# A change to a kernel

A Trainium2 kernel in raw Bass for eight cores. Each change is traced through the code before it is run; then its result is given, and at the end why.

## The inputs

From the reference program:

~~~python
D_MODEL = 1024
BATCH = 16
SEQ = 2048
DEPTH = 1
N_MOD = 9
D_FF = 2816
EPS = 1e-6
ATT_GROUPS = ((128, 1), (512, 4), (2048, 16))
ATT_HEADS_PER_GROUP = 4
ATT_HEADS = ATT_HEADS_PER_GROUP * len(ATT_GROUPS)
ATT_HEAD_DIM = 64
ATT_WIDTH = ATT_HEADS * ATT_HEAD_DIM
ATT_OUT_WIDTH = ATT_HEADS_PER_GROUP * ATT_HEAD_DIM
ALIBI_MAX = 8.0
GLA_HEADS = 4
GLA_KEY_DIM = D_MODEL // 2
GLA_VAL_DIM = D_MODEL
GLA_DK = GLA_KEY_DIM // GLA_HEADS
GLA_DV = GLA_VAL_DIM // GLA_HEADS
GLA_GATE_RANK = 16
GLA_TAU = 16.0
GLA_CHUNK = 64
IN_SPLITS = (ATT_WIDTH, ATT_WIDTH, ATT_WIDTH, GLA_KEY_DIM, GLA_KEY_DIM, GLA_VAL_DIM, GLA_VAL_DIM, GLA_GATE_RANK, D_MODEL, D_MODEL)
IN_WIDTH = sum(IN_SPLITS)
kernel_name = 'hybrid_dilated_attn_gla_macaron_adaln'
def setup_inputs(seed: int = 0) -> dict:
    key = jax.random.key(seed)
    ks = jax.random.split(key, 22)
    f32 = jnp.float32
    def nrm(k, shape, fan_in, scale=1.0):
        return jax.random.normal(k, shape, f32) * (scale * fan_in ** -0.5)
    def gain(k, shape):
        return 1.0 + 0.05 * jax.random.normal(k, shape, f32)
    return {
        'x': jax.random.normal(ks[0], (BATCH, SEQ, D_MODEL), f32),
        'c': jax.random.normal(ks[1], (BATCH, D_MODEL), f32),
        'w_mod': nrm(ks[2], (DEPTH, D_MODEL, N_MOD * D_MODEL), D_MODEL, 0.2),
        'b_mod': 0.01 * jax.random.normal(ks[3], (DEPTH, N_MOD * D_MODEL), f32),
        'g_ffn1': gain(ks[4], (DEPTH, D_MODEL)),
        'ffn1_w1': nrm(ks[5], (DEPTH, D_MODEL, D_FF), D_MODEL),
        'ffn1_w3': nrm(ks[6], (DEPTH, D_MODEL, D_FF), D_MODEL),
        'ffn1_w2': nrm(ks[7], (DEPTH, D_FF, D_MODEL), D_FF),
        'g_mix': gain(ks[8], (DEPTH, D_MODEL)),
        'w_in': nrm(ks[9], (DEPTH, D_MODEL, IN_WIDTH), D_MODEL),
        'q_norm_g': gain(ks[10], (DEPTH, ATT_HEAD_DIM)),
        'k_norm_g': gain(ks[11], (DEPTH, ATT_HEAD_DIM)),
        'gla_gate_up': nrm(ks[12], (DEPTH, GLA_GATE_RANK, GLA_KEY_DIM), GLA_GATE_RANK),
        'gla_gate_bias': 0.1 * jax.random.normal(ks[13], (DEPTH, GLA_KEY_DIM), f32),
        'gla_out_norm_g': gain(ks[14], (DEPTH, GLA_DV)),
        'w_branch_att': nrm(ks[15], (DEPTH, ATT_OUT_WIDTH, D_MODEL), ATT_OUT_WIDTH),
        'w_branch_gla': nrm(ks[16], (DEPTH, GLA_VAL_DIM, D_MODEL), GLA_VAL_DIM),
        'w_out': nrm(ks[17], (DEPTH, D_MODEL, D_MODEL), D_MODEL),
        'g_ffn2': gain(ks[18], (DEPTH, D_MODEL)),
        'ffn2_w1': nrm(ks[19], (DEPTH, D_MODEL, D_FF), D_MODEL),
        'ffn2_w3': nrm(ks[20], (DEPTH, D_MODEL, D_FF), D_MODEL),
        'ffn2_w2': nrm(ks[21], (DEPTH, D_FF, D_MODEL), D_FF),
    }
~~~

## The kernel

This version passes the check below. Parts that the changes do not touch are left out, as marked.

~~~python
import math
from contextlib import ExitStack
import numpy as np
import concourse.bass as bass
import concourse.mybir as mybir
from concourse.bass_utils import run_bass_kernel_spmd
F32 = mybir.dt.float32
BF16 = mybir.dt.bfloat16
AF = mybir.ActivationFunctionType
ALU = mybir.AluOpType
P = 128
S = 2048
D = 1024
DC = 8
NTS = 4
TS = 512
FF = 2816
NB = 2
EPS = 1e-6
DIL = (1, 4, 16)
OFF_AQ, OFF_AK, OFF_AV = 0, 768, 1536
OFF_GQ, OFF_GK, OFF_GV, OFF_GR, OFF_GD, OFF_GA, OFF_GG = 2304, 2816, 3328, 4352, 5376, 5392, 6416
IN_W = 7440
SLOPES = [2.0 ** (-8.0 * (i + 1) / 12.0) for i in range(12)]
C_ID, C_STEP, C_CAUS = 0, 128, 512
C_TOT = 640
ROUNDS = ((0, 8), (8, 8), (16, 6))
STAGES = tuple((ch, gi) for ch in range(2) for gi in (2, 1, 0))
NSTG = 2
NWB = 4
FINAL = [False]
class Signal:
    def __init__(self, sem, table):
        self.sem, self.table, self.n = sem, table, 0
    def add(self, *key):
        self.n += 1
        self.table[key] = self.n
        return self.sem
    def same(self, *key):
        self.table[key] = self.n
    def __call__(self, *key):
        return self.sem, self.table[key] if FINAL[0] else 1
class Landing:
    def __init__(self, sem, table):
        self.sem, self.table, self.n = sem, table, 0
    def add(self, *key):
        self.n += 16
        self.table[key] = self.n
        return self.sem
    def __call__(self, *key):
        return self.sem, self.table[key] if FINAL[0] else 16
class Waiter:
    def __init__(self, eng):
        self.eng, self.seen = eng, {}
    def wait_ge(self, sem, n):
        if n > 0 and self.seen.get(sem.name, 0) < n:
            self.seen[sem.name] = n
            self.eng.wait_ge(sem, n)
class Psum:
    def __init__(self, psum, psum16, rings, drained, where):
        self.f32, self.bf16, self.rings, self.drained = psum, psum16, rings, drained
        self.turn = {k: 0 for k in rings}
        self.holder = {}
        self.where = where
    def take(self, *key, ring=None):
        ring = self.rings[ring or key[0]]
        group = ring[1]
        bank = ring[0][self.turn.setdefault(group, 0) % len(ring[0])]
        self.turn[group] += 1
        old = self.holder.get(bank)
        self.holder[bank] = key
        self.where[key] = bank
        gone = self.drained[old[0]](*old[1:]) if old else (None, 0)
        return self.at(*key), gone
    def at(self, *key):
        b = self.where.get(key, 0)
        return self.f32[:, b * TS:(b + 1) * TS]
    def at16(self, *key):
        b = self.where.get(key, 0)
        return self.bf16[:, b * 2 * TS:(b + 1) * 2 * TS]
class Weights:
    def __init__(self, plan):
        self.plan = plan
        self.order, self.index, self.last = [], {}, {}
    def ask(self, key, kind):
        if key not in self.index:
            self.index[key] = len(self.order)
            self.order.append((key, kind))
        return self.plan["slot"][key] if FINAL[0] else 0
    def done(self, key, job, n):
        self.last[key] = (job, n)
    def settle(self, first):
        slot, before, cast_at, load_at = {}, {}, [], []
        holder, i, floor = {}, 0, 0
        for k, (key, kind) in enumerate(self.order):
            if kind == "wb":
                slot[key] = i % NWB
                place = ("wb", i % NWB)
                i += 1
            else:
                slot[key] = key[-1]
                place = ("w2", key[-1])
            old = holder.get(place)
            holder[place] = key
            before[key] = self.last[old][0] if old else ("mod", 4 + slot[key])
            if kind == "w2" and key[1] == 2 and key[3] == 0:
                before[key] = ("wo", key[2], 1, 1, 7)
            floor = max(floor, self.last[old][1] + 1 if old else first[0])
            cast_at.append(floor)
            load_at.append(max(cast_at[k - NSTG] if k >= NSTG else 0, first[min(k // 2, 2)]))
        self.plan.update(slot=slot, before=before, cast_at=cast_at, load_at=load_at, order=self.order)
def uses(dil, n, nn=1):
    if dil == 16:
        return list(range(NTS))
    if dil == 4:
        return list(range(n, n + nn))
    return sorted(set((n + i) // 4 for i in range(nn)))
def toks(dil, r, n, cnt=P):
    st0 = r + dil * P * n
    return slice(st0, st0 + dil * (cnt - 1) + 1, dil)
def steps_of(gi):
    dil = DIL[gi]
    nb = S // dil // P
    if nb == 1:
        return [[(r0 + a, 0, 1, a * P) for a in range(4)] for r0 in range(0, dil, 4)]
    return [[(r, n, 2, 0), (r, n + 1, 1 if n + 2 == nb else 2, 256)] for r in range(dil) for n in range(0, nb, 2)]
def timetable():
    T = []
    MM = 0.2156
    def at(t, *unit):
        T.append((t, len(T), unit))
    clock = [0.0]
    def pe(d, *unit):
        at(clock[0], *unit)
        clock[0] += d
    def norm_units(l, b, tt, t, uset_at=0):
        at(t + 0.8, "nsq", l, b, tt)
        at(t + 2.4, "nmul", l, b, tt)
        at(t + 6.5, "turn", l, b, tt)
        if tt % 4 == 3:
            at(uset_at + 7.2 if uset_at else t + 7.2, "uset", l, b, tt // 4)
# ... lines 142 to 146 left out
        def back(n=1):
            for _ in range(n):
                if bg:
                    u_ = bg.pop(0)
                    if u_[0] == "mod":
                        at(clock[0] + 0.3, "mset", u_[1])
                    pe(0.45 if u_[0] == "mod" else 0.1, *u_)
# ... lines 154 to 192 left out
    def attention(b):
        def dense(st):
            out = []
            for quarters in ((0, 1, 2), (3,)):
                for nm in "qk":
                    for ts in quarters:
                        out.append(("qk", b, st, nm, ts))
            for vq in range(4):
                out.append(("v", b, st, vq))
            return out
        t0 = clock[0]
        at(t0, "ones", b)
        for st in range(-1, 6):
            n = 0 if st < 0 else len(steps_of(STAGES[st][1]))
            dn = dense(st + 1) if st < 5 else [("gd", b, ts) for ts in range(NTS)] + gla_dense(b, 0)
            core = n * 2.9
            length = (22.9 if st < 5 else 9.0) + core
            length = max(length, n * 3.9)
            for i, un in enumerate(dn):
                t = t0 + (i + 0.3) * length / len(dn)
                at(t, *un)
                if un[0] == "qk":
                    at(t + 3.2, "sum", *un[1:])
            if b == 0 and 0 <= st < 4:
                for i in range(3):
                    t = t0 + (i + 0.5) * length / 3
                    at(t, "mod", 24 + 3 * st + i)
                    at(t + 0.05, "mset", 24 + 3 * st + i)
            if b == 0 and st == 4:
                at(t0 + 5, "modA", 2)
                at(t0 + 5, "modG", 2)
            if st == 5:
                gates(b, 0, t0 + 2.3 * length / len(dn))
            if n:
                for m in range(n):
                    t = t0 + (m + 0.2) * length / n
                    at(t, "sc", b, st, m)
                    at(t + 0.9, "ex", b, st, m)
                    at(t + 4.6, "pv", b, st, m)
            if st in (2, 5):
                for ts in range(NTS):
                    at(t0 + length + 4.2 + 0.1 * ts, "afin", b, st // 3, ts)
            t0 += length
        clock[0] = t0
    def gla_dense(b, s):
        return [("gq", b, s), ("gk", b, s), ("gv", b, s, 0), ("gv", b, s, 1)]
    def gates(b, s, t):
        at(t, "gt", b, s)
        at(t + 3.6, "gt2", b, s)
    def gla(b):
        t0 = clock[0]
        L = 10.2
        for s in range(16):
            if s < 15:
                dn = gla_dense(b, s + 1)
                gates(b, s + 1, t0 - (2.6 if s else 0.5))
                if s == 0:
                    dn = dn[2:] + dn[:2]
            else:
                dn = [("gr", b, 0, ts, dv) for ts in range(2) for dv in range(2)]
            for i, un in enumerate(dn):
                at(t0 + 1.5 + i * L / 5, *un)
            at(t0 + 0.1, "c1", b, s)
            at(t0 + 3.3, "c2", b, s, 0)
            at(t0 + 4.9, "c2", b, s, 1)
            at(t0 + 6.2, "c3", b, s, 0)
            at(t0 + 8.1, "c3", b, s, 1)
            at(t0 + 9.0, "c3n", b, s)
            at(t0 + 12.5, "c4", b, s)
            t0 += L
        rest = [("gr", b, hh, ts, dv) for hh in range(4) for ts in range(NTS) for dv in range(2)][4:]
        for un in rest:
            at(t0, *un)
            t0 += 1.75
        clock[0] = t0
    def merge(b):
        for th in range(2):
            for dp in range(4):
                for j in range(2):
                    for t2 in range(2):
                        pe(10 * MM, "ma", b, th, dp, j, t2)
                for j in range(2):
                    for t2 in range(2):
                        pe(16 * MM, "mb", b, th, dp, j, t2)
# ... lines 277 to 288 left out
        t0 = -36 + 3.8 * t if t < 8 else 32 + 4 * (t - 8)
# ... lines 290 to 302 left out
    T.sort(key=lambda x: (x[0], x[1]))
    return [x[2] for x in T]
def emit(nc, first):
    def din(name, shape):
        return nc.dram_tensor(name, list(shape), F32, kind="ExternalInput").ap()
# ... lines 308 to 325 left out
    y = nc.dram_tensor("y", [NB, S, D], F32, kind="ExternalOutput").ap()
    U = timetable()
# ... lines 328 to 332 left out
    def sb(name, shape, dt):
        return es.enter_context(nc.sbuf_tensor(name, list(shape), dt))
    with es:
        h = sb("h", [P, 16, D], F32)
        u = sb("u", [P, DC, S], BF16)
        KB = 512
        arena = sb("arena", [P, 56 * KB], BF16)
        stg = [sb(f"stg{i}", [P, 2048], F32) for i in range(NSTG)]
        wbs = [sb(f"wb{i}", [P, 2048], BF16) for i in range(NWB)]
        xs = [sb(f"xs{i}", [P, D], BF16) for i in range(4)]
        t32 = [sb(f"t32_{i}", [P, TS], F32) for i in range(4)]
        t16 = [sb(f"t16_{i}", [P, TS], BF16) for i in range(4)]
# ... lines 345 to 360 left out
        psum = es.enter_context(nc.psum_tensor("ps", [P, 8 * TS], F32))
# ... lines 362 to 366 left out
        ev = {n: Signal(es.enter_context(nc.semaphore(f"s_{n}")), tables.setdefault(n, {})) for n in names}
        landed = {n: Landing(es.enter_context(nc.semaphore(f"d_{n}")), tables.setdefault("d" + n, {}))
# ... lines 369 to 384 left out
        ALL = (0, 1, 2, 3, 4, 5, 6, 7)
        LO, HI = (0, 1, 2, 3), (4, 5, 6, 7)
# ... lines 387 to 393 left out
        ps = Psum(psum, psum16, rings, drained, first.setdefault("banks", {}))
        wt = Weights(first.setdefault("plan", {}))
# ... lines 396 to 400 left out
        oss = tiny[:, 16:24].rearrange("p (a c) -> p a c", a=2)
# ... lines 402 to 411 left out
        ident = t32[2][:, 0:P]
        def ar(k0, k1):
            return arena[:, k0 * KB:k1 * KB]
        gbuf = ar(0, 32).rearrange("p (f t) -> p f t", f=8)
        w2buf = ar(32, 48).rearrange("p (f d) -> p f d", f=8)
        acc = ar(0, 16).bitcast(F32).rearrange("p (j t) -> p j t", j=2)
        va = [ar(16 + 6 * i, 22 + 6 * i).rearrange("p (b f) -> p b f", b=16) for i in range(2)]
# ... lines 419 to 424 left out
        gv = [ar(36 + 2 * i, 38 + 2 * i).rearrange("p (c f) -> p c f", c=4) for i in range(2)]
        Sbf = ar(40, 43).rearrange("p (c f) -> p c f", c=6)
        T_ = [ar(43 + i, 44 + i).bitcast(F32) for i in range(2)]
        kt = ar(45, 46).rearrange("p (c f) -> p c f", c=4)
        on = ar(46, 48).rearrange("p (c f) -> p c f", c=4)
        am = [sc[:, i, :].rearrange("p (c f) -> p c f", c=4) for i in range(2)]
        merged = ar(32, 48).rearrange("p (c t) -> p c t", c=8)
        flat = [u[:, 2 * i:2 * i + 2, :].rearrange("p c t -> p (c t)").bitcast(F32) for i in range(4)]
        flat += [ar(8 * i, 8 * i + 8).bitcast(F32) for i in range(3)] + [None]
        flat += [ar(24 + 8 * i, 32 + 8 * i).bitcast(F32) for i in range(4)]
        pstage = [[z.rearrange("p (a b) -> p a b", a=DC)] if z is not None else
                  [g_[:].rearrange("p (a b) -> p a b", a=4) for g_ in gsh] for z in flat]
        pwb = [wbs[t % NWB][:].rearrange("p (a b) -> p a b", a=DC) for t in range(8)]
        pwb += [ar(16 + 4 * (t % 2), 20 + 4 * (t % 2)).rearrange("p (a b) -> p a b", a=DC) for t in range(8, 12)]
        def view(w, c0, ncol):
            return w.rearrange("(kc p) f -> p kc f", p=P)[:, :, c0:c0 + ncol]
        def gdt(ts):
            pb = 32 * (ts % 3)
            return gd[pb:pb + 16, (TS if ts == 3 else 0):(TS if ts == 3 else 0) + TS]
        def earlier(unit, n):
            i = ordinal[unit] - n
            return series[unit[0]][i][1:] if i >= 0 else None
        def sources(key):
            kind = key[0]
            if kind in ("w1", "w3"):
                l, f = key[1], key[3]
                return [(view(ffn_w[l][0 if kind == "w1" else 1], f * P, 256), DC, 256)]
            if kind == "w2":
                l, r, i = key[1], key[3], key[4]
                f0 = ROUNDS[r][0]
                return [(ffn_w[l][2].rearrange("(fc p) d -> p fc d", p=P)[:, f0 + 2 * i:f0 + 2 * i + 2, :], 2, D)]
            if kind == "wmod":
                return [(view(w_mod, key[1] * 256, 256), DC, 256)]
            if kind == "qk":
                ch, gi, off = key[2], key[3], OFF_AQ if key[4] == "q" else OFF_AK
                return [(view(w_in, off + gi * 256 + ch * P, P), DC, P)]
            if kind == "wv":
                return [(view(w_in, OFF_AV + key[3] * 256 + key[2] * P, P), DC, P)]
            if kind == "wgd":
                return [(view(w_in, OFF_GD, 16), DC, 16)]
            if kind == "wgqk":
                return [(view(w_in, OFF_GQ + key[2] * P, P), DC, P), (view(w_in, OFF_GK + key[2] * P, P), DC, P)]
            if kind == "wgv":
                return [(view(w_in, OFF_GV + key[2] * 256, 256), DC, 256)]
            if kind == "wgr":
                return [(view(w_in, OFF_GR + key[2] * 256, 256), DC, 256)]
            if kind == "wga":
                return [(view(w_in, OFF_GA + key[3] * 256, 256), DC, 256)]
            if kind == "wgg":
                return [(view(w_in, OFF_GG + key[3] * 256, 256), DC, 256)]
            if kind == "wba":
                return [(w_branch_att.rearrange("(kc p) d -> p kc d", p=P)[:, :, key[3] * 256:key[3] * 256 + 256], 2, 256)]
            if kind == "wbg":
                return [(view(w_branch_gla, key[3] * 256, 256), DC, 256)]
            if kind == "wo":
                dh, half = key[3], key[4]
                return [(w_out.rearrange("(kc p) d -> p kc d", p=P)[:, half * 4:half * 4 + 4, dh * 512:dh * 512 + 512], 4, 512)]
        def weight(key):
            j = wt.ask(key, "wb")
            o, parts = 0, []
            for (_, a, b_) in sources(key):
                parts.append(wbs[j][:, o:o + a * b_].rearrange("p (a b) -> p a b", a=a))
                o += a * b_
            return parts
        def row_buf(l, b):
            return gsh[(3 * b + l) % 2]
        @block.tensor
        def _(eng):
            q = Waiter(eng)
            def mm(out, lhsT, rhs, start, stop):
                return eng.matmul(out=out, lhsT=lhsT, rhs=rhs, start=start, stop=stop)
            def uready(l, b, ts):
                for i in range(4):
                    q.wait_ge(*(ev["uact"] if i % 2 == 0 else ev["udve"])(l, b, ts, i))
            def dense(job, wv, cols, ts, ring=None):
                out, gone = ps.take(*job, ring=ring)
                q.wait_ge(*gone)
                for kc in range(DC):
                    r = mm(out, wv[:, kc, cols], u[:, kc, ts * TS:(ts + 1) * TS], kc == 0, kc == DC - 1)
                r.then_inc(ev["ps"].add(*job), 1)
            def modmm(t, wv):
                out, gone = ps.take("mod", t, ring="mod" if t < 24 else "qk")
                q.wait_ge(*gone)
                for j in range(2):
                    for kc in range(DC):
                        r = mm(out[:, j * 2:j * 2 + 2], wv[:, kc, j * P:(j + 1) * P], cact[:, kc, :], kc == 0, kc == DC - 1)
                r.then_inc(ev["ps"].add("mod", t), 1)
            for n, un in enumerate(U):
                kind, k = un[0], un[1:]
# ... lines 514 to 523 left out
                elif kind == "mod":
                    t = k[0]
                    wv, = weight(("wmod", t))
                    q.wait_ge(*ev["cast"]("wmod", t))
                    modmm(t, wv)
                    wt.done(("wmod", t), ("mod", t), n)
# ... lines 530 to 590 left out
                elif kind == "sum":
# ... lines 592 to 594 left out
                    q.wait_ge(*ev["sq"](*k))
                    mm(out, bd_bf[:], sc[:, ordinal[un] % 2, :], True, True).then_inc(ev["ps"].add("sum", *k), 1)
                elif kind == "v":
                    b, st, vq = k
# ... lines 599 to 614 left out
                elif kind == "sc":
# ... lines 616 to 624 left out
                    for ts in range(NTS):
                        q.wait_ge(*ev["qkn"](b, st, "q", ts))
                        q.wait_ge(*ev["qkn"](b, st, "k", ts))
                    for idx, (r0, n0, nq, o) in enumerate(un_):
                        for hh in range(2):
                            prt = slice(hh * 64, hh * 64 + 64)
                            r = mm(outs[hh][:, o:o + nq * P], kb[st % 2][prt, toks(dil, r0, n0)],
                                   qb[st % 2][prt, toks(dil, r0, n0, nq * P)], True, True)
                            if idx == len(un_) - 1:
                                r.then_inc(ev["ps"].add("sc", b, st, m, hh), 1)
                elif kind == "pv":
                    b, st, m = k
                    ch, gi = STAGES[st]
                    dil = DIL[gi]
                    nb = S // dil // P
                    q.wait_ge(*ev["ones"](b))
                    un_ = steps_of(gi)[m]
                    for idx, (r0, n0, nq, o) in enumerate(un_):
                        tb = r0 * nb + n0
                        q.wait_ge(*(ev["vact"] if (tb // 4) % 2 == 0 else ev["vdve"])(b, st, tb // 4))
                        for hh in range(2):
                            q.wait_ge(*ev["ex"](b, st, m, hh))
                            e = t16[(m % 2) * 2 + hh]
                            for c_ in range(nq):
                                qb_ = tb + c_
                                job = ("pv", b, st, qb_ // 4, hh)
                                new = qb_ % 4 == 0 and (c_ == 1 or n0 == 0)
                                if new:
                                    _, gone = ps.take(*job)
                                    q.wait_ge(*gone)
                                out = ps.at(*job)
                                r = mm(out[:, (qb_ % 4) * P:(qb_ % 4) * P + P], va[st % 2][:, tb, hh * 64:hh * 64 + P],
                                       e[:, o + c_ * P:o + (c_ + 1) * P], new, tb % 4 == 3 and c_ == 0)
                                full = tb % 4 == 3 and c_ == 0
                                if full:
                                    r.then_inc(ev["ps"].add(*job), 1)
                    if full:
                        ev["ps"].same("pvm", b, st, m)
                    else:
                        r.then_inc(ev["ps"].add("pvm", b, st, m), 1)
                elif kind == "gd":
                    b, ts = k
                    wv, = weight(("wgd", b))
                    q.wait_ge(*ev["cast"]("wgd", b))
                    out, gone = ps.take("gd", b, ts)
                    q.wait_ge(*gone)
                    pb = 32 * (ts % 3)
                    for kc in range(DC):
                        r = mm(out[pb:pb + 16, :], wv[:, kc, :], u[:, kc, ts * TS:(ts + 1) * TS], kc == 0, kc == DC - 1)
                    r.then_inc(ev["ps"].add("gd", b, ts), 1)
                    wt.done(("wgd", b), ("gd", b, ts), n)
                elif kind == "gt":
                    b, s = k
                    hh, ts = s // 4, s % 4
# ... lines 679 to 681 left out
                    pb = 32 * (ts % 3)
                    mm(out, gup[pb:pb + 16, hh * P:(hh + 1) * P], gdt(ts), True, True).then_inc(ev["ps"].add("gt", *k), 1)
                elif kind in ("gq", "gk"):
                    b, s = k
# ... lines 686 to 734 left out
                elif kind == "c3":
# ... lines 736 to 741 left out
                    for j in range(2):
# ... lines 743 to 746 left out
                        if cc > 0:
                            q.wait_ge(*ev["S"](b, s if c4 else s - 1, (c4 - 1) % 4))
                            r = mm(o, qd[p][:, c4 * P:c4 * P + P], Sbf[:, (cc - 1) % 6, :], False, True)
                    r.then_inc(ev["ps"].add("c3", *k), 1)
                elif kind == "c4":
                    b, s = k
# ... lines 753 to 755 left out
                    for c4 in range(4):
                        q.wait_ge(*ev["on"](b, s, c4))
                    for dv in range(2):
                        for c4 in range(4):
# ... lines 760 to 821 left out
        def _(eng):
            q = Waiter(eng)
            def act(out, in_, func, bias=0.0, scale=1.0, accum_out=None):
                return eng.activation(out=out, in_=in_, func=func, bias=bias, scale=scale, accum_out=accum_out)
            def pro(out, in_):
                eng.dma_start(out=out, in_=in_).then_inc(landed["pro"].add("end"), 16)
            for un in U:
                kind, k = un[0], un[1:]
                if kind == "pro":
# ... lines 831 to 844 left out
                    q.wait_ge(*ev["smallT"]())
                    act(cact[:], cT.rearrange("p b n -> p n b"), AF.Silu).then_inc(ev["cact"].add(), 1)
                elif kind == "mod" and k[0] < 12 and k[0] % 2 == 1:
                    t = k[0]
                    if t >= 4:
                        q.wait_ge(*ev["ps"]("mod", t - (2 if t >= 10 else NWB)))
                    q.wait_ge(*landed[f"a{t}"]())
                    for i, src in enumerate(pstage[t]):
# ... lines 853 to 855 left out
                elif kind == "nsq":
# ... lines 857 to 867 left out
                    q.wait_ge(*ev["setup"]())
                    act(xs[kk][:], h[:, tt, :], AF.Square, accum_out=ssq[:, kk:kk + 1]).then_inc(ev["nsq"].add(*k), 1)
                    q.wait_ge(*ev["nsq"](*k))
                    act(rl[:, kk:kk + 1], ssq[:, kk:kk + 1], AF.Ln, kst[:, 0:1], 1.0 / D).then_inc(ev["nln"].add(*k), 1)
                    q.wait_ge(*ev["nln"](*k))
                    act(rr[:, kk:kk + 1], rl[:, kk:kk + 1], AF.Exp, scale=-0.5).then_inc(ev["nrr"].add(*k), 1)
                elif kind == "uset":
                    l, b, g = k
                    q.wait_ge(*ev["ps"]("turn", l, b, 4 * g + 3))
                    q.wait_ge(*ev["modA"](l))
                    for i in (0, 2):
                        for dc in (2 * i, 2 * i + 1):
# ... lines 880 to 882 left out
                elif kind == "ab":
# ... lines 884 to 886 left out
                    q.wait_ge(*ev["ps"]("a", *k))
                    act(t16[ordinal[un] % 4][:], ps.at("a", *k), AF.Silu).then_inc(ev["silu"].add(*k), 1)
                elif kind == "qk":
                    old = earlier(un, 2)
                    if old:
                        q.wait_ge(*ev["ps"]("sum", *old))
                    q.wait_ge(*ev["ps"]("qk", *k))
                    act(sc[:, ordinal[un] % 2, :], ps.at("qk", *k), AF.Square).then_inc(ev["sq"].add(*k), 1)
                elif kind == "sum":
                    r32 = t32[2 + ordinal[un] % 2]
# ... lines 897 to 899 left out
                    q.wait_ge(*ev["ps"]("sum", *k))
                    act(r32[:], ps.at("sum", *k), AF.Ln, kst[:, 0:1], 1.0 / 64).then_inc(ev["rln"].add(*k), 1)
                    q.wait_ge(*ev["rln"](*k))
                    act(r32[:], r32[:], AF.Exp, scale=-0.5).then_inc(ev["rstd"].add(*k), 1)
                elif kind == "v":
                    b, st, vq = k
# ... lines 906 to 909 left out
                elif kind == "ex":
# ... lines 911 to 914 left out
                    if old:
                        q.wait_ge(*ev["ps"]("pvm", *old))
                    for hh in range(2):
                        q.wait_ge(*ev["bias"](b, st, m, hh))
                        act(t16[(m % 2) * 2 + hh][:, 0:w_], t32[hh][:, 0:w_], AF.Exp).then_inc(ev["ex"].add(b, st, m, hh), 1)
                elif kind == "afin":
                    b, c_, ts = k
# ... lines 922 to 926 left out
                    for hh in range(2):
                        q.wait_ge(*ev["drain"](b, 3 * c_ + 2, 3, hh))
                    act(r_[0:64, :], acc[64:128, 0, sl], AF.Ln)
                    act(r_[64:128, :], acc[0:64, 1, sl], AF.Ln).then_inc(ev["aln"].add(*k), 1)
                    q.wait_ge(*ev["aln"](*k))
                    act(r_, r_, AF.Exp, scale=-1.0).then_inc(ev["aexp"].add(*k), 1)
                elif kind == "gd":
                    b, ts = k
# ... lines 935 to 937 left out
                elif kind == "gt":
# ... lines 939 to 945 left out
                    q.wait_ge(*ev["ps"]("gt", b, s))
                    act(et[:], ps.at("gt", b, s), AF.Exp, negb[:, s // 4:s // 4 + 1], -1.0).then_inc(ev["g1"].add(b, s), 1)
                    q.wait_ge(*ev["g1"](b, s))
                    act(et[:], et[:], AF.Ln, kst[:, 1:2]).then_inc(ev["g2"].add(b, s), 1)
                elif kind == "gt2":
                    b, s = k
                    et, bt = t32[2 - 2 * (s % 2)], t32[3 - 2 * (s % 2)]
                    q.wait_ge(*ev["scan"](b, s))
                    if s >= 2:
                        q.wait_ge(*ev["T"](b, s - 2, 0))
                    act(ebl[:, s % 3, :], bt[:, 127:512:128], AF.Exp, scale=-1.0 / 16).then_inc(ev["g4"].add(b, s), 1)
                    act(et[:], bt[:], AF.Exp, kst[:, 2:3], -1.0 / 16).then_inc(ev["g3"].add(b, s), 1)
                    q.wait_ge(*ev["g4"](b, s))
                    q.wait_ge(*ev["g3"](b, s))
                    act(bt[:], bt[:], AF.Exp, scale=1.0 / 16).then_inc(ev["g5"].add(b, s), 1)
                elif kind == "gv":
                    b, s, half = k
# ... lines 963 to 965 left out
                            ev["gva"].add(*k), 1)
                elif kind == "c1":
                    q.wait_ge(*ev["ps"]("c1t", *k))
                    eng.copy(out=kt, in_=ps.at16("c1t", *k)[:, 0:TS].rearrange("p (c f) -> p c f", c=4)).then_inc(ev["kt"].add(*k), 1)
                elif kind == "c2":
                    b, s, i = k
                    for c4 in (2 * i, 2 * i + 1):
                        cc = (s % 4) * 4 + c4
                        if cc < 15:
                            q.wait_ge(*ev["T"](b, s, "chunk", c4))
                            act(Sbf[:, cc % 6, :], T_[cc % 2], AF.Copy, scale=ebl[:, s % 3, c4:c4 + 1]).then_inc(
                                ev["S"].add(b, s, c4), 1)
                elif kind == "c3":
                    b, s, i = k
                    p = s % 2
                    if s:
                        q.wait_ge(*ev["ps"]("c4", b, s - 1))
                    q.wait_ge(*ev["ps"]("c3", *k))
                    for j in range(2):
                        c4 = 2 * i + j
                        r = act(on[:, c4, :], ps.at("c3", *k)[:, j * 256:j * 256 + 256], AF.Square, accum_out=oss[:, p, c4:c4 + 1])
                    r.then_inc(ev["s3"].add(*k), 1)
                elif kind == "c3n":
                    b, s = k
                    p = s % 2
                    q.wait_ge(*ev["s3"](b, s, 1))
                    act(orr[:, p, :], oss[:, p, :], AF.Ln, kst[:, 0:1], 1.0 / 256).then_inc(ev["on3l"].add(*k), 1)
                    q.wait_ge(*ev["on3l"](*k))
                    act(orr[:, p, :], orr[:, p, :], AF.Exp, scale=-0.5).then_inc(ev["on3"].add(*k), 1)
                elif kind == "c4":
                    b, s = k
                    if s % 2 == 0:
                        q.wait_ge(*ev["afin"](b, 1, 3, 1))
                        q.wait_ge(*ev["ps"]("c4", b, s))
                        eng.copy(out=ogla[:, (s // 4) * 2:(s // 4) * 2 + 2, (s % 4) * TS:(s % 4 + 1) * TS],
                                 in_=ps.at16("c4", b, s).rearrange("p (a t) -> p a t", a=2)).then_inc(ev["c4a"].add(b, s), 1)
                elif kind == "gr":
# ... lines 1003 to 1005 left out
                    q.wait_ge(*ev["ps"]("gr", *k))
                    act(t32[2 + ordinal[un] % 2][:], ps.at("gr", *k), AF.Silu).then_inc(ev["sg"].add(*k), 1)
                elif kind in ("ma", "mb"):
                    i = ordinal[un]
# ... lines 1010 to 1015 left out
                    job = "ga" if kind == "ma" else "gg"
                    q.wait_ge(*ev["ps"](job, *k))
                    act(t32[i % 2][:], ps.at(job, *k), AF.Tanh, scale=0.5).then_inc(ev["th"].add("a" if kind == "ma" else "b", *k), 1)
        @block.vector
        def _(eng):
            q = Waiter(eng)
            def tt_(out, in0, in1, op):
                return eng.tensor_tensor(out=out, in0=in0, in1=in1, op=op)
            def ts_(out, in0, s1, s2, op0, op1=None):
                if op1 is None:
                    return eng.tensor_scalar(out=out, in0=in0, scalar1=s1, scalar2=None, op0=op0)
                return eng.tensor_scalar(out=out, in0=in0, scalar1=s1, scalar2=s2, op0=op0, op1=op1)
            def stt(out, in0, s, in1, op0, op1):
                return eng.scalar_tensor_tensor(out=out, in0=in0, scalar=s, in1=in1, op0=op0, op1=op1)
            def modset(t):
                q.wait_ge(*ev["ps"]("mod", t))
                for b in range(NB):
                    r = tt_(modT[:, 2 * t:2 * t + 2, b], ps.at("mod", t)[:, b:4:2], bmodT[:, 2 * t:2 * t + 2], ALU.add)
                r.then_inc(ev["mod"].add(t), 1)
            def modA(l):
                q.wait_ge(*ev["mod"](12 * l + 7))
                for b in range(NB):
                    r = stt(Amod[:, l, :, b], modT[:, l * 24 + 8:l * 24 + 16, b], 1.0, gT[:, l, :], ALU.add, ALU.mult)
                r.then_inc(ev["modA"].add(l), 1)
            for un in U:
                kind, k = un[0], un[1:]
# ... lines 1042 to 1062 left out
                elif kind == "mod":
                    t = k[0]
                    if t < 12 and t % 2 == 0:
                        if t >= 4:
                            q.wait_ge(*ev["ps"]("mod", t - (2 if t >= 10 else NWB)))
                        q.wait_ge(*landed[f"a{t}"]())
                        eng.tensor_copy(out=pwb[t], in_=pstage[t][0]).then_inc(ev["pst0d"].add(t), 1)
# ... lines 1070 to 1073 left out
                elif kind == "modG":
                    l, = k
                    q.wait_ge(*ev["mod"](12 * l + 11))
                    for b in range(NB):
                        r = ts_(Gmod[:, l, :, b], modT[:, l * 24 + 16:l * 24 + 24, b], 1.0, 0.5, ALU.add, ALU.mult)
                    r.then_inc(ev["modG"].add(l), 1)
                elif kind == "rows":
                    l, b = k
                    q.wait_ge(*ev["modG"](l))
                    for half in range(2):
                        tt_(t32[half][:].rearrange("p (a j) -> p a j", a=4), ident_bf[:].unsqueeze(1).to_broadcast([P, 4, P]),
# ... lines 1085 to 1099 left out
                elif kind == "uset":
                    l, b, g = k
                    q.wait_ge(*ev["ps"]("turn", l, b, 4 * g + 3))
                    q.wait_ge(*ev["modA"](l))
                    for i in (1, 3):
                        for dc in (2 * i, 2 * i + 1):
# ... lines 1106 to 1108 left out
                elif kind == "ab":
# ... lines 1110 to 1112 left out
                    q.wait_ge(*ev["ps"]("b", *k))
                    tt_(gbuf[:, f - f0, ts * TS:(ts + 1) * TS], ps.at("b", *k), t16[ordinal[un] % 4][:], ALU.mult).then_inc(
                        ev["g"].add(*k), 1)
                elif kind == "o":
# ... lines 1117 to 1134 left out
                elif kind == "ex":
# ... lines 1136 to 1141 left out
                    for hh in range(2):
# ... lines 1143 to 1153 left out
                        q.wait_ge(*ev["ps"]("sc", b, st, m, hh))
                        stt(tv, sv, -SLOPES[gi * 4 + ch * 2 + hh] * DIL[gi], sp, ALU.mult, ALU.add).then_inc(
                            ev["bias"].add(b, st, m, hh), 1)
                elif kind == "pv":
# ... lines 1158 to 1162 left out
                    if tb % 4 == 3:
                        g = tb // 4
                        for hh in range(2):
# ... lines 1166 to 1170 left out
                            else:
                                av = acc[:, hh, :].rearrange("p (i c) -> p c i", c=16)[:, g * 4:g * 4 + 4, :]
                                pv_ = pv_.rearrange("p (a i) -> p a i", a=4)
                            q.wait_ge(*ev["ps"]("pv", b, st, g, hh))
                            if st == 3:
                                q.wait_ge(*ev["afin"](b, 0, 3, 1))
# ... lines 1177 to 1183 left out
                elif kind == "afin":
# ... lines 1185 to 1188 left out
                    for hh in range(2):
                        pr = slice(hh * 64, hh * 64 + 64)
                        tt_(oatt[pr, c_, sl], acc[pr, hh, sl], r_[pr, :], ALU.mult).then_inc(ev["afin"].add(*k, hh), 1)
                elif kind == "gt":
                    b, s = k
# ... lines 1194 to 1229 left out
                            s2, c2_ = (s, c4 - 2) if c4 >= 2 else (s - 1, c4 + 2)
                            q.wait_ge(*ev["S"](b, s2, c2_))
                        elif s:
                            q.wait_ge(*ev["S"](b, s - 1, 2))
                        if cc == 0:
                            r = eng.tensor_copy(out=T_[0], in_=pu)
                        else:
                            q.wait_ge(*ev["g4"](b, s0))
                            q.wait_ge(*ev["T"](b, s0, "chunk", c0))
                            r = stt(T_[cc % 2], T_[1 - cc % 2], ebl[:, s0 % 3, c0:c0 + 1], pu, ALU.mult, ALU.add)
                        r.then_inc(ev["T"].add(b, s, "chunk", c4), 1)
                    ev["T"].same(b, s, i)
                elif kind == "c3n":
                    b, s = k
                    q.wait_ge(*ev["on3"](*k))
                    for c4 in range(4):
                        ts_(on[:, c4, :], ps.at("c3", b, s, c4 // 2)[:, (c4 % 2) * 256:(c4 % 2) * 256 + 256],
                            orr[:, s % 2, c4:c4 + 1], None, ALU.mult).then_inc(ev["on"].add(b, s, c4), 1)
                elif kind == "c4":
                    b, s = k
                    if s % 2 == 1:
                        q.wait_ge(*ev["ps"]("c4", b, s))
                        eng.tensor_copy(out=ogla[:, (s // 4) * 2:(s // 4) * 2 + 2, (s % 4) * TS:(s % 4 + 1) * TS],
                                        in_=ps.at16("c4", b, s).rearrange("p (a t) -> p a t", a=2)).then_inc(ev["c4d"].add(b, s), 1)
                elif kind == "gr":
                    b, hh, ts, dv = k
                    s = 4 * hh + ts
                    og = ogla[:, hh * 2 + dv, ts * TS:(ts + 1) * TS]
                    q.wait_ge(*(ev["c4d"] if s % 2 else ev["c4a"])(b, s))
                    q.wait_ge(*ev["sg"](*k))
                    stt(og, t32[2 + ordinal[un] % 2][:], gno[:, dv:dv + 1], og, ALU.mult, ALU.mult).then_inc(ev["og"].add(*k), 1)
# ... lines 1261 to 1281 left out
        def _(eng):
# ... lines 1283 to 1285 left out
            for n, un in enumerate(U):
                while done < len(plan["order"]) and plan["cast_at"][done] <= n:
                    key, to = plan["order"][done]
                    size = sum(a * b_ for (_, a, b_) in sources(key))
                    st = stg[done % NSTG][:, 0:size]
                    q.wait_ge(*landed[f"stg{done % NSTG}"](key))
                    q.wait_ge(*ev["ps"](*plan["before"][key]))
                    if key[0] == "w2":
                        l, b, r_, i = key[1:]
                        q.wait_ge(*ev["rows"](l, b, 1))
                        r = eng.tensor_tensor(out=w2buf[:, 2 * i:2 * i + 2, :], in0=st.rearrange("p (a b) -> p a b", a=2),
                                              in1=row_buf(l, b)[:].unsqueeze(1).to_broadcast([P, 2, D]), op=ALU.mult)
                    elif key[0] == "wo":
                        b, th, dh, half = key[1:]
                        q.wait_ge(*ev["rows"](1, b, 1))
                        r = eng.tensor_tensor(
                            out=wbs[plan["slot"][key]][:].rearrange("p (a b) -> p a b", a=4), in0=st.rearrange("p (a b) -> p a b", a=4),
                            in1=row_buf(1, b)[:, dh * TS:(dh + 1) * TS].unsqueeze(1).to_broadcast([P, 4, TS]), op=ALU.mult)
                    else:
                        r = eng.tensor_copy(out=wbs[plan["slot"][key]][:, 0:size], in_=st)
                    r.then_inc(ev["cast"].add(*key), 1)
                    done += 1
                if un[0] == "ones":
                    b, = un[1:]
                    q.wait_ge(*ev["ps"]("o", 0, b, 2, 15, 1))
                    eng.memset(va[0][:, :, 64:128], 1.0)
                    eng.memset(va[1][:, :, 64:128], 1.0).then_inc(ev["ones"].add(b), 1)
        @block.sync
        def _(eng):
            q = Waiter(eng)
            plan = wt.plan
            done = 0
            for n, un in enumerate(U):
                while done < len(plan["order"]) and plan["load_at"][done] <= n:
                    key, _ = plan["order"][done]
                    if done >= NSTG:
                        q.wait_ge(*ev["cast"](*plan["order"][done - NSTG][0]))
                    o = 0
                    for (src, a, b_) in sources(key):
# ... lines 1325 to 1348 left out
def build_nc():
    first = {}
    for final in (False, True):
        FINAL[0] = final
        nc = bass.Bass("TRN2", target_bir_lowering=False, dynamic_dma_scratch_size=1024)
        emit(nc, first)
    return nc
def make_consts():
# ... lines 1357 to 1360 left out
    BIG = 1.0e4
# ... lines 1362 to 1368 left out
_NC_CACHE = {}
def _run(inputs, ncores=8):
    key = ncores
    if key not in _NC_CACHE:
# ... lines 1373 to 1397 left out
def kernel(**inputs):
    res = _run(inputs)
    return np.concatenate([np.asarray(r["y"], dtype=np.float32) for r in res.results], axis=0)
~~~

## The check

Each version is built for the chip and then run in the instruction-level simulator with its race detector on. The run must end, and the outputs must be finite and agree with the reference within bounds. A version can fail by a data race, a semaphore race, a deadlock, NaN or inf, wrong values, a read of memory that it has not written, or a refusal by the build. The simulator fills memory that was never written with NaN and refuses most reads of bytes that still belong to an earlier tile.

## Change 1, to the kernel above

~~~diff
--- before.py
+++ after.py
@@ -213,14 +213,6 @@
                 at(t, *un)
                 if un[0] == "qk":
                     at(t + 3.2, "sum", *un[1:])
-            if b == 0 and 0 <= st < 4:
-                for i in range(3):
-                    t = t0 + (i + 0.5) * length / 3
-                    at(t, "mod", 24 + 3 * st + i)
-                    at(t + 0.05, "mset", 24 + 3 * st + i)
-            if b == 0 and st == 4:
-                at(t0 + 5, "modA", 2)
-                at(t0 + 5, "modG", 2)
             if st == 5:
                 gates(b, 0, t0 + 2.3 * length / len(dn))
             if n:
@@ -252,13 +244,19 @@
                 dn = [("gr", b, 0, ts, dv) for ts in range(2) for dv in range(2)]
             for i, un in enumerate(dn):
                 at(t0 + 1.5 + i * L / 5, *un)
+            if b == 0 and 1 <= s < 13:
+                at(t0 + 3.0, "mod", 23 + s)
+                at(t0 + 3.05, "mset", 23 + s)
+            if b == 0 and s == 13:
+                at(t0 + 3.0, "modA", 2)
+                at(t0 + 3.0, "modG", 2)
             at(t0 + 0.1, "c1", b, s)
             at(t0 + 3.3, "c2", b, s, 0)
             at(t0 + 4.9, "c2", b, s, 1)
             at(t0 + 6.2, "c3", b, s, 0)
             at(t0 + 8.1, "c3", b, s, 1)
             at(t0 + 9.0, "c3n", b, s)
-            at(t0 + 12.5, "c4", b, s)
+            at(t0 + 16.0, "c4", b, s)
             t0 += L
         rest = [("gr", b, hh, ts, dv) for hh in range(4) for ts in range(NTS) for dv in range(2)][4:]
         for un in rest:
@@ -638,29 +636,32 @@
                     dil = DIL[gi]
                     nb = S // dil // P
                     q.wait_ge(*ev["ones"](b))
-                    un_ = steps_of(gi)[m]
-                    for idx, (r0, n0, nq, o) in enumerate(un_):
+                    def values(tb, hh, e, qb_, new, full):
+                        job = ("pv", b, st, qb_ // 4, hh)
+                        if new:
+                            _, gone = ps.take(*job)
+                            q.wait_ge(*gone)
+                        r = mm(ps.at(*job)[:, (qb_ % 4) * P:(qb_ % 4) * P + P], va[st % 2][:, tb, hh * 64:hh * 64 + P], e, new, full)
+                        if full:
+                            r.then_inc(ev["ps"].add(*job), 1)
+                        return r
+                    cross = gi == 0 and m % 2 == 0 and m > 0
+                    if cross:
+                        for hh in range(2):
+                            r = values(2 * m - 1, hh, t16[2 + hh][:, 384:512], 2 * m, True, False)
+                        r.then_inc(ev["ps"].add("pvm", b, st, m - 1), 1)
+                    for (r0, n0, nq, o) in steps_of(gi)[m]:
                         tb = r0 * nb + n0
                         q.wait_ge(*(ev["vact"] if (tb // 4) % 2 == 0 else ev["vdve"])(b, st, tb // 4))
                         for hh in range(2):
                             q.wait_ge(*ev["ex"](b, st, m, hh))
                             e = t16[(m % 2) * 2 + hh]
-                            for c_ in range(nq):
-                                qb_ = tb + c_
-                                job = ("pv", b, st, qb_ // 4, hh)
-                                new = qb_ % 4 == 0 and (c_ == 1 or n0 == 0)
-                                if new:
-                                    _, gone = ps.take(*job)
-                                    q.wait_ge(*gone)
-                                out = ps.at(*job)
-                                r = mm(out[:, (qb_ % 4) * P:(qb_ % 4) * P + P], va[st % 2][:, tb, hh * 64:hh * 64 + P],
-                                       e[:, o + c_ * P:o + (c_ + 1) * P], new, tb % 4 == 3 and c_ == 0)
-                                full = tb % 4 == 3 and c_ == 0
-                                if full:
-                                    r.then_inc(ev["ps"].add(*job), 1)
-                    if full:
+                            r = values(tb, hh, e[:, o:o + P], tb, n0 == 0 and tb % 4 == 0, tb % 4 == 3)
+                            if nq == 2 and tb % 4 != 3:
+                                r = values(tb, hh, e[:, o + P:o + 2 * P], tb + 1, False, False)
+                    if tb % 4 == 3 and nq == 1:
                         ev["ps"].same("pvm", b, st, m)
-                    else:
+                    elif tb % 4 != 3:
                         r.then_inc(ev["ps"].add("pvm", b, st, m), 1)
                 elif kind == "gd":
                     b, ts = k
@@ -978,12 +979,10 @@
                 elif kind == "c3":
                     b, s, i = k
                     p = s % 2
-                    if s:
-                        q.wait_ge(*ev["ps"]("c4", b, s - 1))
                     q.wait_ge(*ev["ps"]("c3", *k))
                     for j in range(2):
                         c4 = 2 * i + j
-                        r = act(on[:, c4, :], ps.at("c3", *k)[:, j * 256:j * 256 + 256], AF.Square, accum_out=oss[:, p, c4:c4 + 1])
+                        r = act(t16[c4][:, 0:256], ps.at("c3", *k)[:, j * 256:j * 256 + 256], AF.Square, accum_out=oss[:, p, c4:c4 + 1])
                     r.then_inc(ev["s3"].add(*k), 1)
                 elif kind == "c3n":
                     b, s = k
@@ -1242,6 +1241,8 @@
                 elif kind == "c3n":
                     b, s = k
                     q.wait_ge(*ev["on3"](*k))
+                    if s:
+                        q.wait_ge(*ev["ps"]("c4", b, s - 1))
                     for c4 in range(4):
                         ts_(on[:, c4, :], ps.at("c3", b, s, c4 // 2)[:, (c4 % 2) * 256:(c4 % 2) * 256 + 256],
                             orr[:, s % 2, c4:c4 + 1], None, ALU.mult).then_inc(ev["on"].add(b, s, c4), 1)
~~~

### Trace

1. Hunks, in the diff's order.
 - `timetable.attention`: units "mod"/"mset" 24–35 and "modA"/"modG" 2 leave stages 0–4 of b=0. `gla` gains them: "mod" 23+s for s=1..12 and "modA"/"modG" at s=13. They touch the "qk" ring of PSUM, the `wbs` slots, `cact` and `modT`.
 - "c4" moves from t0+12.5 to t0+16.0. It touches `on`, the c4 bank and `ogla`.
 - Tensor "pv": the value product that opens a new bank moves from step m-1 to step m. It touches `t16`, `va`, the pv banks and the signal "pvm".
 - Scalar "c3": the Square dump goes to `t16[c4][:, 0:256]` instead of `on`, and the wait on "c4" goes.
 - Vector "c3n": the wait on "c4" of s-1 arrives here.

2. Index coverage of the moved mods. `23 + s` for s=1 is 24, for s=12 is 35: twelve tiles, as before. `modA(2)` waits on mod 31 and "modG" 2 on mod 35, both set before s=13. They come before the merge and before any layer-2 norm of b=0. The indices are complete.

3. "pv" with gi=0 (nb=16, eight steps). Step 0: tb=0 does qb 0 (new) and 1; tb=1 does 1 and 2. Step 1: tb=2 does 2, 3; tb=3 does qb 3 with full, and its second product is skipped by `tb % 4 != 3`. Step 2: `cross` gives `values(3, hh, t16[2 + hh][:, 384:512], 4, True, False)`. Step 1 is odd, so its exponentials lie in `t16[2 + hh]`, with tb=3 at o=256, so its second half is 384:512. That is the right slice. Last step 7: tb=15 has nq=1, full, and `same` records pvm. The sums agree with the old ones.

4. Is "pvm" still posted for every step? For gi=0 and odd m below 7, neither final branch runs; the next step posts `add("pvm", b, st, m - 1)` after both cross products. For gi=1, tb%4==3 has nq=1, so `same` holds. For gi=2, every step ends on tb=r0+3 with nq=1, likewise. "ex" of m+1 on the scalar queue waits for pvm of m-1, now posted in "pv" m, which itself needs only "ex" m. A step lasts at least 3.9, so "ex" m+1 stands at 4.8 and "pv" m at 4.6 on one scale. No cycle. The new bank opens with start=True once and later column groups use False, so the zero-region rule holds: per the Trainium skill's PSUM page, the first clears the bits of the whole bank and disjoint columns then overwrite.

5. `t16` as the Square dump. Last readers are the "pv" matmuls. The scalar engine waits `ev["ps"]("c3", *k)`, a later count of the same tensor signal, and the tensor-engine page says matmuls complete in program order. Successive dumps: c3n waits `s3(b,s,1)` before the next chunk's c3. Each `t16` has 512 columns, and c4 runs 0..3 over four buffers. Closed.

6. `on` without the scalar wait. The vector engine writes it in c3n after `ev["ps"]("c4", b, s - 1)`. The c4 of s-1 stands at 16.0-10.2=5.8 of chunk s, before c3n at 9.0. Last chunk: c4(15) stands 5.8 after the loop, while the "gr" units that read s=15 come about 45 after it. Ordered.

7. Does each moved "mod" find its weight slot free? `weight(("wmod", t))` asks a "wb" slot, `slot[key] = i % NWB`, NWB=4, in order of first ask. `settle` lets a cast happen only after the old holder's last use: `floor = max(floor, self.last[old][1] + 1 ...)`, and gpsimd waits `ev["ps"](*plan["before"][key])`. So a weight that stays live must see at most three newer asks before its last use.
 In attention, per stage the asks were q, mod, k, mod, v, mod. v reused q's slot after q's last use (unit 6, while v is unit 8). That fit.

8. The same by hand in `gla`. `sources` slices "wgqk" by `key[2] * P` over 512 columns and "wgv" by `key[2] * 256` over 1024: the head index. The exact key in "gq"/"gk"/"gv" is left out; these forms point to one weight per (b, head), used by four chunks. Iteration s issues gq, gk, gv of s+1.
 - wgqk0 in slot x, wgv0 in x+1.
 - s=1: mod 24 → x+2. s=2: mod 25 → x+3; head 0 ends here with gq/gk/gv of chunk 3.
 - s=3: gq(4) at 1.5 asks wgqk1 → x (old wgqk0, finished). mod 26 at 3.0 → x+1 (old wgv0, finished). gv(4) at 5.58 asks wgv1 → x+2 (old mod 24).
 - s=4: mod 27 → x+3 (old mod 25).
 - s=5: mod 28 → x, old holder wgqk1.
 wgqk1 serves chunks 4–7; its last use is gk(7), in iteration s=6 at 3.54. mod 28 stands in iteration s=5 at 3.0, before it.

9. Follow that to the engines. `before[("wmod", 28)]` is the gk(7) job. gpsimd waits for that tensor signal before casting mod 28. The tensor queue, at unit "mod" 28, waits `ev["cast"]("wmod", 28)`, and gk(7) is later in the same queue. gpsimd waits on the tensor engine, the tensor engine on gpsimd. Nothing else posts either signal, so both stop, then the rest. No timing at run time avoids it.

10. Remaining place: the PSUM bank of "mod" from the "qk" ring. Which banks it shares is left out; gates of s+1 come before gq(s+1), so dense jobs can drain in their own unit, and `take` waits on the holder's drain. No failure follows from the printed lines.

11. Weighing. The pv, `t16` and `on` edits close. The moved mods overrun the ring of four weight slots while a head's weights are live, which stops the run on every schedule. The reservation is the unseen key: if "wgqk" and "wgv" were asked anew per chunk, the ring would turn freely. Forecast: a deadlock in GLA of b=0, around chunk 5.

Verdict before the run: it deadlocks (chance of passing: 17 in 100).

### Result

The version deadlocked.

~~~text
DeadlockException: Deadlock detected!
simulate(): machine quiescent with 5 timeline(s) still parked — deadlock:
  Core 0: PE waits for PL, PL waits for PE.
  Core 0: PE is stuck at I-5950 (EventSemaphore, just before kernel.py:493): s_cast (Sem111) is 72 and must be >= 73. PL I-31725 (TensorCopy, kernel.py:1306) would add 1, but comes 1 instruction after I-31724, where PL is stuck; 225 more instructions would add to it.
  Core 0: PL is stuck at I-31724 (EventSemaphore, just before kernel.py:1306): s_ps (Sem100) is 679 and must be >= 695. PE I-5967 (Matmult, kernel.py:493) would add 1, but comes 17 instructions after I-5950, where PE is stuck; 1869 more instructions would add to it.
  Core 0: DVE is stuck at I-27779 (EventSemaphore, just before kernel.py:1022): s_ps (Sem100) is 679 and must be >= 680. PE I-5967 (Matmult, kernel.py:493) would add 1, but comes 17 instructions after I-5950, where PE is stuck; 1869 more instructions would add to it.
  Core 0: ACT is stuck at I-23132 (EventSemaphore, just before kernel.py:826): s_T (Sem147) is 19 and must be >= 20. DVE I-27785 (TensorScalarPtr, kernel.py:1028) would add 1, but comes 6 instructions after I-27779, where DVE is stuck; 100 more instructions would add to it.
  Core 0: SP is stuck at I-32475 (EventSemaphore, just before kernel.py:1326): s_cast (Sem111) is 72 and must be >= 73. PL I-31725 (TensorCopy, kernel.py:1306) would add 1, but comes 1 instruction after I-31724, where PL is stuck; 225 more instructions would add to it.
~~~

## Trying a fix

Steps 8 and 9 hold. PE, in "mod" 28, needs `s_cast` 73; PL, before that cast, needs `s_ps` 695, likely gk(7), while PE stands at 679. With the mods kept in the four shared `wbs` slots, the repair must ask at most two mods between a head's first `wgqk` use and its last.

~~~diff
--- before.py
+++ after.py
@@ -246,6 +246,7 @@
                 at(t0 + 1.5 + i * L / 5, *un)
             if b == 0 and 1 <= s < 13:
-                at(t0 + 3.0, "mod", 23 + s)
-                at(t0 + 3.05, "mset", 23 + s)
+                t = t0 + (3.0, 3.0, 4.2, 1.0)[s % 4]
+                at(t, "mod", 23 + s)
+                at(t + 0.05, "mset", 23 + s)
             if b == 0 and s == 13:
                 at(t0 + 3.0, "modA", 2)
~~~

Per head the asks become wgqk, wgv, two mods, a third after gk's last use at 3.54, and a fourth after gv's last use, before the next gq at 1.5. Each slot's old holder then finishes first. All twelve mods stay in `gla` and precede modA and modG. The new positions at 4.2 and 1.0 shift the turns of the shared PSUM ring, whose banks are left out; chunks after 5 are also untested. Both risks look modest. Chance of passing: 82 in 100.

The patched version passed the check.

The patch cures the deadlock: no cast now waits for a later job of the PE queue, and no order is added. It gives up the even spacing of the mods. "Per head", with "a fourth", is false for two heads: head 0 gets three mods, 24 to 26, and head 3 only 35. The runs fit the guess at gk(7), which no message names, and do not test each new place alone; the patched version was not run on a chip.

## Why change 1 failed

A unit may take the slot of an old weight only when that weight's last use precedes it on the PE queue. `slot[key] = i % NWB` and `before[key]` in `settle` set the rule: the fourth later ask waits for the holder's last job. In the kernel before the change the mods stood in attention, where each holder had finished by then. A chip would hang too, since each queue waits on the other.

The trace in hindsight. Steps 8 and 9 decided it, with the right chunk and slot. Step 4 is false in "which itself needs only "ex" m": "pv" m also waits for `ones`, `vact` or `vdve`, and `gone`. The count of slots rested on left-out "gq"/"gk"/"gv" keys; the results bear out that a head's weights stay live over four chunks. The patched version keeps the pv, `t16` and `on` edits, so the simulator accepts them there; that settles nothing about a chip. Which banks the "qk" ring shares stays open, though the moved mods pass with it.

To carry over. When units that ask for a buffer from a small ring move to another phase, list the asks in their new order and check that each old holder's last use precedes the ask that takes its slot on the same queue.
